# A change to a kernel

A Trainium2 kernel in raw Bass. Each change is traced through the code before it is run; then its result is given, and at the end why.

## The inputs

From the reference program:

~~~python
D_MODEL = 1024
BATCH = 1
SEQ = 1024
DEPTH = 1
N_META = 16
CHUNK = 128
Q_BLOCK = 128
PAD = CHUNK - N_META
D_SSD = 2 * D_MODEL
SSD_HEAD_DIM = 64
H_SSD = D_SSD // SSD_HEAD_DIM
SSD_GROUPS = 4
D_STATE = 128
CONV_K = 4
CONV_DIM = D_SSD + 2 * SSD_GROUPS * D_STATE
H_ATT = 16
ATT_HEAD_DIM = 64
D_ATT = H_ATT * ATT_HEAD_DIM
N_COLS = D_SSD + CONV_DIM + H_SSD + D_ATT + 3 * D_ATT + H_ATT + 2 * D_MODEL
EPS = 1e-6
PLE_DIM = 256
HEAD_DIM = 64
DIFF_HEADS = 4
DIFF_QK = 2 * HEAD_DIM
DIFF_V = 2 * HEAD_DIM
DIFF_WIDTH = DIFF_HEADS * DIFF_V
DIL_HEADS = 8
DIL_WIDTH = DIL_HEADS * HEAD_DIM
DIL_PATTERNS = ((128, 1), (512, 4), (2048, 16))
MIX_WIDTH = DIFF_WIDTH + DIL_WIDTH
NORM_EPS = 1e-6
MASK_VALUE = -1e30
IN_SPLIT_SIZES = (
    DIFF_HEADS * DIFF_QK,
    DIFF_HEADS * DIFF_QK,
    DIFF_WIDTH,
    DIL_WIDTH,
    DIL_WIDTH,
    DIL_WIDTH,
    MIX_WIDTH,
)
IN_WIDTH = sum(IN_SPLIT_SIZES)
_drawn_inputs = setup_inputs
def setup_inputs(seed=0):
    out = dict(first_inputs(seed))
    for name, value in second_inputs(seed + 1).items():
        if name != "x":
            out[name + "_2"] = value
    return out
def setup_inputs(seed=0):
    import zlib
    import numpy as np
    out = dict(_drawn_inputs(seed))
    spreads = {}
    factors = {'mix_norm_g_2': 6.635,
     'diff_q_norm_g_2': 8.0,
     'diff_k_norm_g_2': 8.0,
     'lambda_q1_2': 6.07,
     'lambda_k1_2': 4.399,
     'lambda_k2_2': 3.909,
     'diff_sub_norm_g_2': 8.0,
     'dil_q_norm_g_2': 8.0,
     'dil_k_norm_g_2': 8.0,
     'ple_norm_g_2': 8.0}
    for name, (base, spread) in spreads.items():
        noise = np.random.default_rng([zlib.crc32(name.encode()), seed]).standard_normal(out[name].shape)
        drawn = base * np.exp(spread * noise) if base else spread * noise
        out[name] = __import__('jax').numpy.asarray(drawn.astype(out[name].dtype))
    for name, factor in factors.items():
        out[name] = (out[name] * factor).astype(out[name].dtype)
    return out
~~~

## The kernel

This version passes the check below. Parts that the changes do not touch are left out, as marked.

~~~python
import concourse.bass as bass
from concourse import mybir
from contextlib import ExitStack
import math
F32 = mybir.dt.float32
F32R = mybir.dt.float32r
BF16 = mybir.dt.bfloat16
ALU = mybir.AluOpType
ACT = mybir.ActivationFunctionType
P = 128
D = 1024
T = 1024
META = 16
L = META + T
KT = D // P
# ... lines 16 to 21 left out
THIRDS = [(0, 348), (348, 696), (696, 1040)]
EARLY = 4
HALVES = [(META, META + 512), (META + 512, L)]
# ... lines 25 to 55 left out
def gemm_k(nc, out, w_hi, w_lo, a_hi, a_lo, k, kk=KT, first=True, final=True):
    nc.tensor.matmul(out, w_hi[:, k], a_hi, start=(k == 0 and first), stop=False)
    nc.tensor.matmul(out, w_hi[:, k], a_lo, start=False, stop=False)
    return nc.tensor.matmul(out, w_lo[:, k], a_hi, start=False, stop=(k == kk - 1 and final))
def gemm(nc, out, w_hi, w_lo, a_hi, a_lo, kk=KT):
    for k in range(kk):
        last = gemm_k(nc, out, w_hi, w_lo, a_hi(k), a_lo(k), k, kk)
# ... lines 63 to 66 left out
class Weights:
    def __init__(self, nc, ctx, src):
        self.nc, self.src, self.base = nc, src, -2
        self.raw = ctx.enter_context(nc.sbuf_tensor("w_raw", [P, 2, KT, P], F32))
        self.hi = ctx.enter_context(nc.sbuf_tensor("w_hi", [P, 2, KT, P], F32R))
        self.lo = ctx.enter_context(nc.sbuf_tensor("w_lo", [P, 2, KT, P], F32R))
        s = lambda n: ctx.enter_context(nc.semaphore("w_" + n))
        self.loaded = [s("loaded0"), s("loaded1")]
# ... lines 75 to 78 left out
        self.used = s("used")
# ... lines 80 to 82 left out
    def load(self, eng, i, per, n, row=None):
        m = i * per + (self.base + n + 2)
        eng.wait_ge(self.raw_free, m + 1)
        src = self.src[bass.ds(m if row is None else row, 1)].rearrange("a p k -> (a p) k")
        eng.dma_start(self.raw[:, n % 2].rearrange("p k n -> p (k n)"), src).then_inc(self.loaded[n % 2], 16)
    def split(self, eng, i, per, n):
        m = i * per + (self.base + n + 2)
        r = n % 2
        eng.wait_ge(self.loaded[r], i * (8 * per) + 8 * (self.base + n - r + 2) + 16)
        eng.wait_ge(self.used, m + 1)
        eng.sem_inc(self.turns, 1)
        self.nc.gpsimd.tensor_scalar(self.hi[:, r], self.raw[:, r], 1.0, 1.0, ALU.mult, ALU.mult).then_inc(self.hi_done, 1)
        eng.wait_ge(self.hi_done, m + 1)
        self.nc.gpsimd.tensor_tensor(self.lo[:, r], self.raw[:, r], self.hi[:, r].bitcast(F32),
                                     ALU.subtract).then_inc(self.ready, 1)
        eng.wait_ge(self.ready, m + 1)
        eng.sem_inc(self.raw_free, 1)
# ... lines 100 to 104 left out
def lead_phase(nc, K, xT, gain, u_hi, u_lo):
    NCH = CH + 1
    with ExitStack() as ctx:
# ... lines 108 to 114 left out
        turned, copied, squared, rooted, inverted, diag_ok, spread, scaled, hi_ok, lo_ok = (s(n) for n in
            ["turned", "copied", "squared", "rooted", "inverted", "diag", "spread", "scaled", "hi", "lo"])
        block = ctx.enter_context(nc.Block())
        ps = K.psum
# ... lines 119 to 221 left out
def ssd_phase(nc, K, u_hi, u_lo, sm):
    NCH, NP = CH + 1, 6 * 3
    with ExitStack() as ctx:
        sb = lambda n, sh, dt=F32: ctx.enter_context(nc.sbuf_tensor(n, sh, dt))
        W = K.W
# ... lines 227 to 230 left out
        feats = sb("conv_out", [P, 6, L])
# ... lines 232 to 235 left out
        sq = sb("squares", [P, 2, T])
# ... lines 237 to 244 left out
        y_ok, st_ok = s("y"), s("states")
        xdt_ok, cb_ok, seg_ok, m_ok = s("xdt"), s("cb"), s("seg"), s("m")
# ... lines 247 to 253 stand in the diff
        B = {n: tok(i, SM) for i, n in enumerate(["raw", "v", "e", "w", "l", "q", "t", "sp"])}
        adt, alast = tok(8, SSD_H), zf[:, NCH * SM * 8 + NCH * SSD_H:NCH * SM * 8 + 2 * NCH * SSD_H].rearrange("p (c n) -> p c n", c=NCH)
        row = lambda t, i: t[:, :, :, :].rearrange("p s h l -> p (s h l)")[0:SM, L * i:L * i + L]
        rows, ncT, eh, el = row(seg, 0), row(seg, 1), row(cd, 0), row(cd, 1)
        onesL = sq[:, :, :].rearrange("p a t -> p (a t)")[0:SM, 0:L]
        F = slice(SSD_H, SM)
        whi, wlo = sb("wdf_hi", [P, KT, SM], F32R), sb("wdf_lo", [P, KT, SM], F32R)
# ... lines 261 to 267 stand in the diff
            ["adt", "cum_mm", "combined", "back_mm", "back", "diff", "small"])
        fill_mm, fill_ok, fill_st = s("gate_mm"), s("gate_copied"), s("gate_stored")
        nc_ok, eh_ok, el_ok, acs_out, st = d("nc"), d("ech_hi"), d("ech_lo"), d("acs_out"), d("stored")
        block = ctx.enter_context(nc.Block())
        ps = K.psum
        bank = lambda n, w=512: ps[:, 512 * n:512 * n + w]
# ... lines 274 to 276 left out
        def groups(eng, one):
            for g in range(GROUPS):
# ... lines 279 to 286 stand in the diff
            for g in range(GROUPS):
                for n in range(10):
                    W.load(sp, g, 10, n)
                    if g == 0 and n == 5:
                        sp.wait_ge(back_ok, 2)
                        sp.dma_start(K.s["acs"], rows[0:SSD_H, META:L]).then_inc(acs_out, 16)
# ... lines 293 to 299 left out
            for i in range(EARLY):
                W.load(sp, GROUPS - 1, 10, 10 + i)
            sp.wait_ge(stored, 64 * GROUPS + 16)
# ... lines 303 to 309 stand in the diff
            W.split(pool, 0, 0, -1)
            for g in range(GROUPS):
                for n in range(6):
                    W.split(pool, g, 10, n)
                if g == 0:
                    pool.wait_ge(sm_ok, 1)
                for c in range(8):
                    Lc = META if c == 0 else P
# ... lines 318 to 322 left out
                    if c % 2 == 1:
                        W.split(pool, g, 10, 6 + c // 2)
            for i in range(EARLY - 2):
# ... lines 326 to 334 stand in the diff
                    if t >= 1:
                        pe.wait_ge(raw_ok, g * NP + 3 * t + j - 2)
                    if (g, t, j) == (0, 5, 2):
# ... lines 338 to 346 stand in the diff
                pe.wait_ge(w_split, 1)
                for j, (a, b) in enumerate(THIRDS):
                    gemm(nc, ps[0:SM, 512 * (3 + j):512 * (3 + j) + b - a], whi, wlo,
                         lambda k: u_hi[:, k, a:b], lambda k: u_lo[:, k, a:b]).then_inc(rows_mm, 1)
# ... lines 351 to 371 left out
            def one(g, more):
                for t in range(1, 6):
# ... lines 374 to 378 left out
                    if g == 0 and t == 4:
# ... lines 380 to 386 stand in the diff
                    if c >= 1:
                        pe.wait_ge(xdt_ok, g * 9 + c)
                    for f in range(4):
                        last = nc.tensor.transpose(ps[0:n, 1024 + P * f:1024 + P * f + P], feats[:, f, a:b], K.ident[:, :])
# ... lines 391 to 393 left out
                    if c >= 2:
                        pe.wait_ge(cb_ok, g * 8 + c - 1)
                    if c <= 7:
                        last = nc.tensor.transpose(ps[0:n, 1536:1536 + P], feats[:, 4, a:b], K.ident[:, :])
# ... lines 398 to 402 left out
                def zunit(u):
# ... lines 404 to 411 left out
                    gemm(nc, bank(0), W.hi[:, t % 2], W.lo[:, t % 2],
                         lambda k: u_hi[:, k, a:b], lambda k: u_lo[:, k, a:b]).then_inc(zproj, 1)
# ... lines 414 to 454 left out
                if more:
# ... lines 456 to 470 stand in the diff
        def _(act):
            act.sem_inc(rooted, 2)
# ... lines 473 to 477 left out
            def take(g, t):
                act.wait_ge(conv_ok, g * 6 + t + 1)
                for j, (a, b) in enumerate(THIRDS):
                    act.wait_ge(proj_ok, g * NP + 3 * t + j + 1)
                    if j == 2:
                        act.sem_inc(W.used, 1)
                    src = bank(6 + j if (g, t) == (0, 0) and j < 2 else 3 * (t % 2) + j, b - a)
                    nc.scalar.activation(raw[:, t % 2, 3 + a:3 + b], src, ACT.Copy).then_inc(raw_ok, 1)
            def one(g, more):
                def silu(t):
                    act.wait_ge(conv_ok, g * 6 + t + 3)
                    nc.scalar.activation(feats[:, t], feats[:, t], ACT.Silu).then_inc(silu_ok, 1)
# ... lines 490 to 509 left out
                for t in range(1, 6):
# ... lines 511 to 524 left out
                    elif t == 4:
                        act.wait_ge(back_mm, 1)
                        nc.scalar.activation(rows[:, META:L], ps[0:SM, 3072:4096], ACT.Copy).then_inc(back_ok, 1)
                        nc.scalar.activation(rows[:, 0:META], ps[0:SM, 512 * 5 + 400:512 * 5 + 400 + META], ACT.Copy).then_inc(back_ok, 1)
# ... lines 529 to 554 left out
                    nc.scalar.activation(z[:, f], z[:, f], ACT.Silu).then_inc(zsilu, 1)
                for f in range(4):
# ... lines 557 to 565 stand in the diff
                        if h == 1:
                            act.sem_inc(W.used, 1)
                        nc.scalar.activation(z[:, i, 512 * h:512 * h + 512], bank(2 * i + h), ACT.Copy).then_inc(fill_ok, 1)
                    act.wait_ge(fill_ok, 2 * i + 2)
# ... lines 570 to 576 stand in the diff
                if not more:
                    early_gate(1)
# ... lines 579 to 585 stand in the diff
            for j, (a, b) in enumerate(THIRDS):
                act.wait_ge(rows_mm, j + 1)
# ... lines 588 to 590 left out
        def _(dve):
# ... lines 592 to 595 left out
            sc = Chain(dve, dchn)
            def softplus():
                raw_, v, e, w, l, q, t, sp = (B[n] for n in ("raw", "v", "e", "w", "l", "q", "t", "sp"))
                dve.wait_ge(K.kept, 16 * KT)
                sc.link(nc.vector.memset(raw_, 0.0))
# ... lines 601 to 607 stand in the diff
                dve.wait_ge(exped, 1)
                ts(w, e, 1.0, None, ALU.add).then_inc(one_ok, 1)
                dve.wait_ge(one_ok, 1)
                sc.link(ts(t, w, -1.0, 1e-30, ALU.add, ALU.max))
# ... lines 612 to 617 left out
                sc.link(tt(t, t, q, ALU.add))
# ... lines 619 to 649 left out
            for g in range(GROUPS):
# ... lines 651 to 686 left out
                def decay_c(d):
# ... lines 688 to 690 left out
                    tt(cd[:, d % 3], cd[:, d % 3], feats[:, 5, a:b].unsqueeze(1).to_broadcast([P, HG, P]), ALU.mult).then_inc(cd_ok, 1)
                def mask(d):
                    dve.wait_ge(bturn, g * 9 + d + 1)
                    tt(cb[:, d % 2], ps[:, 1664:1664 + P], K.tri[:, :], ALU.mult).then_inc(cb_ok, 1)
                    dve.wait_ge(cb_ok, g * 8 + d)
                    dve.wait_ge(exp_ok, g * 8 + d)
                    tt(seg[:, d % 3], seg[:, d % 3], cb[:, d % 2].unsqueeze(1).to_broadcast([P, HG, P]), ALU.mult).then_inc(m_ok, 1)
                def carry(c):
# ... lines 699 to 704 left out
                        dve.wait_ge(y_ok, g * 8 + c - 1)
                    ch.link(tt(heads(state[:, c % 2]), heads(state[:, (c - 1) % 2]),
# ... lines 707 to 712 stand in the diff
                    for f in range(4):
                        last = stt(feats[:, f, a:b], feats[:, f, a:b], par[:, g, 30 + f:31 + f],
                                   ps[:, 512 * y_bank(c) + P * f:512 * y_bank(c) + P * (f + 1)], ALU.mult, ALU.add)
# ... lines 716 to 743 left out
                skip(8)
                dve.wait_ge(y1_ok, g * 8 + 8)
# ... lines 746 to 751 stand in the diff
                for f in range(4):
                    stt(feats[:, f, META:L], feats[:, f, META:L], par[:, g, 34 + f:35 + f], rms[:, :], ALU.mult, ALU.mult).then_inc(yf_ok, 1)
                dve.wait_ge(yf_ok, g * 4 + 4)
                assert ch.n == ch.per, ch.n
def ssd_out_phase(nc, K, u_hi, u_lo, res, late):
    NY = 16
    with ExitStack() as ctx:
        sb = lambda n, sh, dt=F32: ctx.enter_context(nc.sbuf_tensor(n, sh, dt))
        W = K.W
        yraw = sb("yo_raw", [P, NY, 512])
# ... lines 762 to 764 left out
        hi_ok, lo_ok, done, copied, stored = s("hi"), s("lo"), s("done"), s("copied"), K.pssd_st
# ... lines 766 to 768 left out
        ps = K.psum
# ... lines 770 to 772 left out
        def _(sp):
            for h in range(2):
                for k in range(NY):
                    W.load(sp, h, NY, k)
            sp.wait_ge(gate_st, 32)
        @block.gpsimd
        def _(pool):
# ... lines 780 to 786 stand in the diff
            W.wait(pe, 0, NY, -1)
            for h, (a, b) in enumerate(HALVES):
                gemm(nc, gate_bank(1, h), W.hi[:, 1], W.lo[:, 1], lambda k: u_hi[:, k, a:b], lambda k: u_lo[:, k, a:b]).then_inc(gate_mm, 1)
            for h in range(2):
                for f in range(8):
                    pe.wait_ge(copied, h * 8 + f + 1)
                    for p in range(2):
                        W.wait(pe, h, NY, 2 * f + p)
                        for k in range(KT):
                            if f == 0:
                                pe.wait_ge(lo_ok, h * NY + 8 * p + k + 1)
# ... lines 798 to 801 left out
        def _(act):
# ... lines 803 to 807 left out
            def split(h, k):
                act.wait_ge(y_in[k // 4], 16 * h + 16)
                nc.scalar.activation(y_hi[:, k], yraw[:, k], ACT.Copy).then_inc(hi_ok, 1)
            def release(n):
                act.wait_ge(done, n + 1)
                act.sem_inc(W.used, 1)
# ... lines 814 to 865 left out
def fox_phase(nc, K, u_hi, u_lo, fm):
# ... lines 867 to 897 left out
    with ExitStack() as ctx:
        sb = lambda n, sh, dt=F32: ctx.enter_context(nc.sbuf_tensor(n, sh, dt))
        W = K.W
# ... lines 901 to 919 left out
        stored = [s("stored0"), s("stored1")]
        carried, cleared = s("carried"), s("cleared")
        block = ctx.enter_context(nc.Block())
        ps = K.psum
# ... lines 924 to 933 left out
        def _(sp):
            def lines(g, r):
                for j in range(2):
                    src = nc_src[g, j:j + 1] if isinstance(g, int) else nc_src[bass.ds(g, 1), j]
                    sp.dma_start(ncb[:, j], src.to_broadcast([P, L])).then_inc(nc_in, 16)
# ... lines 939 to 947 left out
            def section(i, q):
# ... lines 949 to 952 left out
                for n in range(2, 4):
                    W.load(sp, i, 8, 4 + 4 * q + n)
# ... lines 955 to 958 left out
            for r in range(2):
                sp.wait_ge(K.pssd_st[r], 16 * 8)
# ... lines 961 to 966 stand in the diff
        def passes(one):
# ... lines 968 to 1226 left out
        def _(dve):
            def low(p, r, u):
                a, b = cols[u]
                dve.wait_ge(proj_act, index(p, u) + 1)
                hi, lo = ((q_hi, q_lo) if tile[u] == 0 else (k_hi, k_lo))
# ... lines 1232 to 1316 left out
def merge_phase(nc, K, u_hi, u_lo, fm, h_hi, h_lo):
    with ExitStack() as ctx:
        sb = lambda n, sh, dt=F32: ctx.enter_context(nc.sbuf_tensor(n, sh, dt))
        W = K.W
# ... lines 1321 to 1327 left out
        b_in, unit, sig_ok, g1_ok, g2_ok, gm, m_ok = s("bin"), s("unit"), s("sig"), s("g1"), s("g2"), s("gm"), s("m")
        stored = [s("stored0"), s("stored1")]
# ... lines 1330 to 1334 left out
        FULL = KT - EARLY // 2
        units_to = lambda f: 6 * min(f, FULL) + 2 * max(f - FULL, 0)
        out_bank = lambda f: 0 if f == KT - 1 else 2048
        block = ctx.enter_context(nc.Block())
        ps = K.psum
        def store(act, f):
            act.wait_ge(m_ok, f + 1)
            act.dma_start(K.s["merged"][f], pssd[:, f % 2]).then_inc(stored[f % 2], 16)
            if f + 2 < KT:
                act.wait_ge(stored[f % 2], 16 * (f // 2 + 1))
                act.dma_start(pssd[:, f % 2], K.s["pssd"][f + 2]).then_inc(p_in[f % 2], 16)
        @block.sync
        def _(sp):
            sp.dma_start(bias[:, :], K.d["gate_bias"]).then_inc(b_in, 16)
            for n in range(3 * KT - EARLY):
                W.load(sp, 0, 0, n)
# ... lines 1351 to 1359 stand in the diff
            for f in range(KT):
                for n in range(3) if f < FULL else [2]:
# ... lines 1362 to 1372 left out
                    for h in range(2):
                        if n < 2:
                            act_hi = lambda k: u_hi[:, k, META + 512 * h:META + 512 * (h + 1)]
                            act_lo = lambda k: u_lo[:, k, META + 512 * h:META + 512 * (h + 1)]
# ... lines 1377 to 1380 left out
                        gemm(nc, ps[:, o:o + 512], wh, wl, act_hi, act_lo).then_inc(unit, 1)
            for u in range(2):
                W.wait(pe, 0, 0, 3 * KT - EARLY + u)
# ... lines 1384 to 1390 stand in the diff
                nc.scalar.activation(h_hi[:, k, 0:512], head(k), ACT.Copy).then_inc(mh_ok, 1)
# ... lines 1392 to 1408 left out
            for f in range(KT):
                for n in range(2):
                    for h in range(2):
                        if f < FULL:
                            act.wait_ge(unit, 6 * f + 2 * n + h + 1)
                            if h == 1:
                                act.sem_inc(W.used, 1)
# ... lines 1416 to 1423 left out
                if f == KT - 2:
# ... lines 1425 to 1428 left out
                    act.wait_ge(unit, 6 * FULL - 2)
# ... lines 1430 to 1435 left out
                    high(7)
                act.wait_ge(unit, units_to(f + 1))
                act.sem_inc(W.used, 1)
            store(act, KT - 1)
            for f in (KT - 2, KT - 1):
                act.wait_ge(stored[f % 2], 64)
        @block.vector
        def _(dve):
# ... lines 1444 to 1455 left out
            def low(k):
                dve.wait_ge(mh_ok, k + 1)
                nc.vector.tensor_tensor(h_lo[:, k, 0:512], head(k), h_hi[:, k, 0:512].bitcast(F32), ALU.subtract).then_inc(ml_ok, 1)
            for f in range(KT):
# ... lines 1460 to 1467 left out
                for h in range(2):
                    c = slice(512 * h, 512 * (h + 1))
                    dve.wait_ge(unit, units_to(f + 1) - 1 + h)
# ... lines 1471 to 1480 left out
def post_phase(nc, K, a_hi, a_lo, o1, x1, row_of):
    UNITS = 2 * KT
# ... lines 1483 to 1487 left out
    with ExitStack() as ctx:
        sb = lambda n, sh, dt=F32: ctx.enter_context(nc.sbuf_tensor("o_" + n, sh, dt))
        W = K.W
        raw, o0, x0 = sb("raw", [P, KT, 512]), sb("first", [P, KT, 512]), sb("x", [P, KT, 512])
        sq, sqx, un, rs = sb("sq", [P, 2, 512]), sb("sqx", [P, 4, 512]), sb("un", [P, 2, 512]), sb("rs", [P, 512])
# ... lines 1493 to 1497 left out
        hi_ok, lo_ok, unit, copied, squared, summed = (s(n) for n in ["hi", "lo", "unit", "copied", "squared", "summed"])
        rooted, inverted, scaled, added, sqx_ok, sumx = (s(n) for n in ["rooted", "inverted", "scaled", "added", "sqx", "sumx"])
        un_ok, h_hi, h_lo, kept = s("un"), s("h_hi"), s("h_lo"), s("kept")
        block = ctx.enter_context(nc.Block())
        ps = K.psum
        bank = lambda n: ps[:, 512 * n:512 * n + 512]
        OUT, SUM0, SUMX, SUM1 = 6, 2, 3, 0
# ... lines 1505 to 1512 stand in the diff
            for k in range(KT):
                sp.dma_start(raw[:, k], K.s["merged"][k][:, SECOND]).then_inc(m_in[k], 16)
            for n in range(2, 4):
                W.load(sp, 0, 0, n, row_of(n + 2))
            for k in range(KT):
                sp.dma_start(x1(k), K.s["xT"][k][:, SECOND]).then_inc(x1_in, 16)
            for n in range(4, UNITS):
                W.load(sp, 0, 0, n, row_of(n + 2))
# ... lines 1521 to 1531 stand in the diff
            def total(u):
                pe.wait_ge(squared, u + 1)
                nc.tensor.matmul(bank(SUM1 if u // KT else SUM0), K.ones[:, :], sq[:, u % 2], start=(u % KT == 0), stop=(u % KT == KT - 1)).then_inc(summed, 1)
            def total_x(k):
                pe.wait_ge(sqx_ok, k + 1)
                nc.tensor.matmul(bank(SUMX), K.ones[:, :], sqx[:, k % 4], start=(k == 0), stop=(k == KT - 1)).then_inc(sumx, 1)
            pe.sem_inc(unit, 2)
            for u in range(2, UNITS):
# ... lines 1540 to 1549 left out
                last.then_inc(unit, 1)
# ... lines 1551 to 1558 left out
        def _(act):
# ... lines 1560 to 1562 left out
            def root(n, src):
                nc.scalar.activation(rs[:, :], src, ACT.Sqrt, scale=1.0 / D, bias=K.eps[:, 0:1]).then_inc(rooted, 1)
            for u in range(UNITS):
# ... lines 1566 to 1574 left out
                for k in squares_in.get(u, []):
                    act.wait_ge(added, k + 1)
                    least(act, sumx, k - 3)
                    nc.scalar.activation(sqx[:, k % 4], x0[:, k], ACT.Square).then_inc(sqx_ok, 1)
                if u == 13:
                    act.wait_ge(sumx, KT)
                    root(1, bank(SUMX))
                for k in highs_in.get(u, []):
# ... lines 1583 to 1589 stand in the diff
                nc.scalar.activation(o1(f) if u // KT else o0[:, f], bank(OUT + u % 2), ACT.Identity, scale=gain_o[:, f:f + 1]).then_inc(copied, 1)
        @block.vector
        def _(dve):
# ... lines 1593 to 1596 left out
            def invert(n):
                dve.wait_ge(rooted, n + 1)
                nc.vector.reciprocal(rs[:, :], rs[:, :]).then_inc(inverted, 1)
                dve.wait_ge(inverted, n + 1)
            def split(k):
                dve.wait_ge(h_hi, k + 1)
                tt(a_lo[:, k, FIRST], un[:, k % 2], a_hi[:, k, FIRST].bitcast(F32), ALU.subtract).then_inc(h_lo, 1)
# ... lines 1604 to 1629 left out
def mixers_phase(nc, K, u_hi, u_lo, strips, pt, S, o1, x1, row_of):
    PASSES, DIFF, U, SPAN = 8, 4, 16, 2 * T - P
# ... lines 1632 to 1684 left out
    with ExitStack() as ctx:
        sb = lambda n, sh, dt=F32: ctx.enter_context(nc.sbuf_tensor("a_" + n, sh, dt))
        W = K.W
# ... lines 1688 to 1691 left out
        sq, un = sb("sq", [P, 2, 512]), sb("un", [P, 2, 512])
# ... lines 1693 to 1700 left out
        gfull, gfree, sfull, sfree = s("proj_full"), s("proj_free"), s("small_full"), s("small_free")
        sq_ok, rs_ok, rs_c, un_ok, hi_ok, lo_ok = s("squared"), s("rs"), s("rs_chain"), s("scaled"), s("hi"), s("lo")
# ... lines 1703 to 1707 left out
        stored = [s(f"stored{i}") for i in range(3)]
# ... lines 1709 to 1711 left out
        ps = K.psum
# ... lines 1713 to 1746 left out
        def _(sp):
# ... lines 1748 to 1757 left out
            def store(p, h):
                n = 2 * p + h
                sp.wait_ge(y_ok, n + 1)
                sp.dma_start(K.s["mix"][p][:, 512 * h:512 * h + 512], zT[:, n % 3]).then_inc(stored[n % 3], 16)
            def load(n):
                W.load(sp, 0, 0, n, row_of(n + 2))
            def keep(ks):
# ... lines 1765 to 1772 stand in the diff
            load(3)
            keep(range(3, KT))
            for n in range(4, 9):
                load(n)
            for p in range(PASSES):
                q = p + 1
                if p == LAST:
                    sp.wait_ge(gfull, 8 * PASSES)
# ... lines 1781 to 1791 left out
                if p == LAST:
                    for k in range(LAST):
# ... lines 1794 to 1797 left out
                        sp.wait_ge(stored[2 * k % 3], 16 * (2 * k // 3) + 16)
                        sp.dma_start(mixed(k), K.s["mix"][k][:, 0:512]).then_inc(mix_in[k % 2], 16)
                if q < PASSES:
                    load(4 * q + 6)
                    load(4 * q + 7)
# ... lines 1803 to 1808 stand in the diff
        @block.gpsimd
        def _(pool):
            def split_rows(q, g):
                c = number_of(q, g)
                if g in (GK0, GK1):
                    at = slice(512 * g, 512 * g + 512)
                    hi, lo = k_hi[:, q % 2, at], k_lo[:, q % 2, at]
                    least(pool, st_ok, 16 * (q - 1))
                else:
                    n = 2 * q + g - GQ0
                    hi, lo = q_hi[:, n % 3], q_lo[:, n % 3]
                    least(pool, st_ok, 16 * (q - 1) + (8 if g == GQ1 else 0))
                pool.wait_ge(un_ok, c + 1)
                nc.gpsimd.tensor_copy(hi, un[:, c % 2]).then_inc(hi_ok, 1)
                pool.wait_ge(hi_ok, c + 1)
                nc.gpsimd.tensor_tensor(lo, un[:, c % 2], hi.bitcast(F32), ALU.subtract).then_inc(lo_ok, 1)
            opening = {1: 0, 2: 1, 3: 2, 4: 3, 5: 4, 7: 5, 9: 6}
            for p in range(-1, PASSES):
                q = p + 1
                for x in range(U):
                    if q < PASSES and x in normed_at(q):
                        split_rows(q, normed_at(q)[x])
                    if p < 0:
                        if x in opening:
                            W.split(pool, 0, 0, opening[x])
                    elif x == 0:
                        W.split(pool, 0, 0, 4 * p + 7)
                    elif x in (4, 8, 12) and q < PASSES:
                        W.split(pool, 0, 0, 4 * q + 3 + x // 4)
            pool.wait_ge(w_got, 16)
            pw4 = pw.rearrange("p (b c) -> p b c", b=4)
# ... lines 1840 to 1845 stand in the diff
                n = 8 * q + place(q, g)
                a = 512 * (g % 2)
                if k == 0:
                    least(pe, gfree, n - 1)
                    if q == 0 or g % 2 == 0:
                        W.wait(pe, 0, 0, tile_of(q, g))
                if n == KT // 2:
                    pe.wait_ge(lox_ok, k + 1)
                w = tile_of(q, g) % 2
                last = gemm_k(nc, gbank(n), W.hi[:, w], W.lo[:, w], u_hi[:, k, a:a + 512], u_lo[:, k, a:a + 512], k)
                if k == KT - 1:
                    last.then_inc(gfull, 1)
            def extra(it):
# ... lines 1859 to 1866 left out
                if kind == "S":
                    pe.wait_ge(sq_ok, number_of(q, g) + 1)
# ... lines 1869 to 1952 left out
            for p in range(-1, PASSES):
                q = p + 1
                for x in range(U):
                    X = nexts(p, x)
# ... lines 1957 to 1967 left out
                    for n, (g, k) in enumerate(gemms):
# ... lines 1969 to 1972 left out
                        for j in totals_x.get((x, n + 1), []) if p < 0 else []:
                            pe.wait_ge(sqx_ok, j + 1)
                            nc.tensor.matmul(ps[:, 512:1024], K.ones[:, :], sqx(j), start=(j == 0), stop=(j == KT - 1)).then_inc(sumx, 1)
# ... lines 1976 to 1991 left out
            for u in range(2):
                W.wait(pe, 0, 0, 36 + u)
# ... lines 1994 to 2000 stand in the diff
                n = 8 * q + place(q, g)
                act.wait_ge(gfull, n + 1)
                if ends_tile(q, g):
                    act.sem_inc(W.used, 1)
                if g <= GQ1:
                    c = number_of(q, g)
                    least(act, un_ok, c - 1)
                    nc.scalar.activation(sq[:, c % 2], gbank(n), ACT.Square).then_inc(sq_ok, 1)
# ... lines 2009 to 2131 left out
            for p in range(-1, PASSES):
                q = p + 1
                for x in range(U):
                    X = nexts(p, x)
# ... lines 2136 to 2173 left out
            serve(("D", PASSES - 1, 1))
            for n in range(13, 2 * KT):
                take_ple(n)
            for f in range(2):
                act.wait_ge(ple_st[f], 64)
        @block.vector
        def _(dve):
            tt, stt = nc.vector.tensor_tensor, nc.vector.scalar_tensor_tensor
            def low_p(k):
                for h in range(2):
                    dve.wait_ge(p_hi_ok, 2 * k + h + 1)
                    tt(p_lo(k, h), ps[:, GB + 512 * h:GB + 512 * h + 512], p_hi(k, h).bitcast(F32), ALU.subtract).then_inc(p_lo_ok, 1)
            def low_mix(k):
                dve.wait_ge(mix_hi, k + 1)
                tt(u_lo[:, k, 0:512], mixed(k), u_hi[:, k, 0:512].bitcast(F32), ALU.subtract).then_inc(mix_lo, 1)
            def add(X):
# ... lines 2190 to 2196 left out
                tt(pt[:, X % 3], ps[:, score_bank(X):score_bank(X) + 1024].rearrange("p (j c) -> p j c", j=2), strip, ALU.add).then_inc(add_ok, 1)
            def scale(q, g):
# ... lines 2199 to 2204 left out
                stt(un[:, c % 2], un[:, c % 2], gain, sq[:, c % 2], ALU.mult, ALU.mult).then_inc(rs_c, 1)
                dve.wait_ge(step_ok, roots[it] + 1)
                dve.wait_ge(rs_c, c + 1)
                stt(un[:, c % 2], ms(it), 1.5, un[:, c % 2], ALU.add, ALU.mult).then_inc(un_ok, 1)
# ... lines 2209 to 2316 left out
            for p in range(-1, PASSES):
                q = p + 1
                for x in range(U):
                    X = nexts(p, x)
# ... lines 2321 to 2353 left out
def tail_phase(nc, K, xr, a_hi, a_lo):
    UNITS = 2 * KT
    roots_of = {1: [0, 1], 2: [2, 3], 3: [4, 5], 4: [6, 7]}
    half_of = lambda u: slice(512 * (u // KT), 512 * (u // KT) + 512)
    with ExitStack() as ctx:
        sb = lambda n, sh, dt=F32: ctx.enter_context(nc.sbuf_tensor("t_" + n, sh, dt))
        W = K.W
        raw = sb("raw", [P, KT, 512])
        sq, un, rs = sb("sq", [P, 2, 512]), sb("un", [P, 2, 512]), sb("rs", [P, 512])
# ... lines 2363 to 2367 left out
        hi_ok, lo_ok, unit, added, squared, summed = (s(n) for n in ["hi", "lo", "unit", "added", "squared", "summed"])
        rooted, inverted, scaled, r_hi, r_lo = (s(n) for n in ["rooted", "inverted", "scaled", "r_hi", "r_lo"])
        gate_mm, sig_ok, prod_ok, sum_ok, turned, copied = (s(n) for n in
            ["gate_mm", "sig", "prod", "sum", "turned", "copied"])
        stored = [s(f"stored{i}") for i in range(4)]
        block = ctx.enter_context(nc.Block())
        ps = K.psum
        GAIN = K.gains[:, 3 * KT:4 * KT]
        bank = lambda n: ps[:, 512 * n:512 * n + 512]
# ... lines 2377 to 2379 left out
        row_of = lambda c: W.row + c % KT + KT * (c // UNITS)
        @block.sync
        def _(sp):
# ... lines 2383 to 2387 left out
                    sp.dma_start(xr[:, :, 512:T], K.s["xT"].rearrange("k p t -> p k t")[:, :, 512:T]).then_inc(x1_in, 16)
# ... lines 2389 to 2396 stand in the diff
                sp.dma_start(raw[:, k], K.s["mix"][k][:, 512:T]).then_inc(mix_in[k], 16)
            back(1)
            for n in range(3, 2 * UNITS - 2):
                W.load(sp, 0, 0, n, row_of(n + 2))
                if 4 <= n < 4 + KT:
                    sp.dma_start(ple[:, n - 4], K.s["ple"][n - 4]).then_inc(ple_in[(n - 4) % 2], 16)
                if n >= UNITS + 3:
                    store(n - UNITS - 3)
            for v in range(UNITS - 5, UNITS):
                store(v)
            for i in range(4):
# ... lines 2408 to 2414 stand in the diff
            def total(u):
                pe.wait_ge(squared, u + 1)
                nc.tensor.matmul(bank(SUM + u // KT), K.ones[:, :], sq[:, u % 2], start=(u % KT == 0), stop=(u % KT == KT - 1)).then_inc(summed, 1)
# ... lines 2418 to 2424 left out
            pe.sem_inc(unit, 2)
            for u in range(2, UNITS):
# ... lines 2427 to 2433 left out
                last.then_inc(unit, 1)
# ... lines 2435 to 2437 left out
            for v in range(UNITS):
                f, c = v % KT, half_of(v)
                W.wait(pe, 0, 0, UNITS + v)
                if v < 2:
                    pe.wait_ge(added, UNITS - 1 + v)
# ... lines 2443 to 2455 left out
        def _(act):
# ... lines 2457 to 2459 left out
            def root(h):
                act.wait_ge(summed, KT * h + KT)
                least(act, scaled, KT * h)
                nc.scalar.activation(rs[:, :], bank(SUM + h), ACT.Sqrt, scale=1.0 / D, bias=K.eps[:, 0:1]).then_inc(rooted, 1)
# ... lines 2464 to 2466 left out
            def back(v):
                act.wait_ge(turned, v + 1)
                least(act, stored[v % 4], 16 * (v // 4))
                nc.scalar.activation(raw[:, v % 4], bank(TURN + v % 2), ACT.Copy).then_inc(copied, 1)
            for u in range(UNITS):
# ... lines 2472 to 2475 left out
                    root(0)
# ... lines 2477 to 2483 stand in the diff
            act.wait_ge(lo_ok, KT)
            for v in range(UNITS):
# ... lines 2486 to 2490 left out
                act.sem_inc(W.used, 1)
# ... lines 2492 to 2497 left out
        def _(dve):
# ... lines 2499 to 2502 left out
            def invert(h):
                dve.wait_ge(rooted, h + 1)
# ... lines 2505 to 2535 left out
def program(nc, d, s):
    K = Kernel(d, s)
    with ExitStack() as top:
        sb = lambda n, sh, dt=F32: top.enter_context(nc.sbuf_tensor(n, sh, dt))
        K.psum = top.enter_context(nc.psum_tensor("psum", [P, 4096], F32))
        K.ident, K.ones = sb("ident", [P, P]), sb("ones", [P, P])
        K.eps = sb("eps", [P, 1])
        K.pairs = sb("pairs", [P, P])
        K.neglam, K.outgain = sb("neglam", [P, 1]), sb("outgain", [P, 1])
        K.gains = sb("gains", [P, 4 * KT])
        K.W = Weights(nc, top, K.d["w_all"])
        uh = sb("u_h", [P, 2 * KT * L], F32R)
        u_hi, u_lo = (uh[:, i * KT * L:(i + 1) * KT * L].rearrange("p (k t) -> p k t", k=KT) for i in range(2))
        h_hi, h_lo = (uh[:, i * KT * T:(i + 1) * KT * T].rearrange("p (k t) -> p k t", k=KT) for i in range(2))
        K.kept = top.enter_context(nc.semaphore("xT_kept"))
        K.pssd_st = [top.enter_context(nc.semaphore(f"pssd_stored{r}")) for r in range(2)]
# ... lines 2552 to 2606 left out
    I = {k: np.asarray(v) for k, v in inputs.items()}
# ... lines 2608 to 2679 left out
~~~

## The check

Each version is built for the chip and then run in the instruction-level simulator with its race detector on. The run must end, and the outputs must be finite and agree with the reference within bounds. A version can fail by a data race, a semaphore race, a deadlock, NaN or inf, wrong values, a read of memory that it has not written, or a refusal by the build. The simulator fills memory that was never written with NaN and refuses most reads of bytes that still belong to an earlier tile.

## Change 1, to the kernel above

~~~diff
--- before.py
+++ after.py
@@ -247,7 +247,7 @@
         rowexp_ok, cd_ok = s("rowexp"), s("c_decay")
         h_ok, y1_ok = s("h"), s("y1")
         b_ok, exp_ok, xst_ok = s("btok"), s("exp"), s("xst")
-        u_ok, sq_ok, norm_sum, rooted, yf_ok, stored = s("u"), s("sq"), s("normsum"), s("rooted"), s("yf"), s("stored")
+        u_ok, sq_ok, paired, norm_sum, rooted, yf_ok, stored = s("u"), s("sq"), s("paired"), s("normsum"), s("rooted"), s("yf"), s("stored")
         dchain = s("dve_chain")
         zf = z[:, :, :].rearrange("p f t -> p (f t)")
         tok = lambda i, w: zf[:, NCH * SM * i:NCH * SM * i + NCH * w].rearrange("p (c n) -> p c n", c=NCH)
@@ -261,7 +261,7 @@
         wraw = rms[:, 0:KT * SM].rearrange("p (k n) -> p k n", k=KT)
         brow, sgn, arow, aneg = rms[:, 512:512 + SM], rms[:, 576:576 + SM], rms[:, 640:640 + SSD_H], rms[:, 704:704 + SSD_H]
         d = lambda n: semaphore(nc, ctx, "dtf_" + n)
-        w_in, w_hi, w_split, dchn = d("loaded"), d("whigh"), d("wsplit"), d("dve")
+        w_in, wdf_in, w_hi, w_split, dchn = d("loaded"), d("wdf_loaded"), d("whigh"), d("wsplit"), d("dve")
         rows_mm, rows_ok, tok_mm, abs_ok, one_ok, exped, logged, aexp = (d(n) for n in
             ["rows_mm", "rows", "tok_mm", "abs", "one_plus", "exped", "logged", "a_exp"])
         adt_ok, cum_mm, comb_ok, back_mm, back_ok, diff_ok, sm_ok = (d(n) for n in
@@ -279,8 +279,8 @@
                 one(g, g + 1 < GROUPS)
         @block.sync
         def _(sp):
+            sp.dma_start(wraw, K.d["wdf"]).then_inc(wdf_in, 16)
             sp.dma_start(par[:, :, :], K.d["conv_par"]).then_inc(par_in, 16)
-            sp.dma_start(wraw, K.d["wdf"]).then_inc(w_in, 16)
             sp.dma_start(brow, K.d["dtf_bias"].to_broadcast([P, SM])).then_inc(w_in, 16)
             sp.dma_start(arow, K.d["a_log"].to_broadcast([P, SSD_H])).then_inc(w_in, 16)
             sp.sem_inc(stored, 16)
@@ -303,7 +303,7 @@
             sp.wait_ge(fill_st, 16 * (EARLY - 2))
         @block.gpsimd
         def _(pool):
-            pool.wait_ge(w_in, 48)
+            pool.wait_ge(wdf_in, 16)
             nc.gpsimd.tensor_copy(whi[:, :, :], wraw).then_inc(w_hi, 1)
             pool.wait_ge(w_hi, 1)
             nc.gpsimd.tensor_tensor(wlo[:, :, :], wraw, whi[:, :, :].bitcast(F32), ALU.subtract).then_inc(w_split, 1)
@@ -326,9 +326,10 @@
                 W.split(pool, GROUPS - 1, 10, 10 + i)
         @block.tensor
         def _(pe):
-            def project(g, t):
+            def project(g, t, js=range(3)):
                 W.wait(pe, g, 10, t)
-                for j, (a, b) in enumerate(THIRDS):
+                for j in js:
+                    a, b = THIRDS[j]
                     if (g, t) == (0, 0) and j < 2:
                         pe.sem_inc(proj_ok, 1)
                         continue
@@ -338,9 +339,10 @@
                         pe.wait_ge(back_ok, 2)
                     gemm(nc, bank(3 * (t % 2) + j, b - a), W.hi[:, t % 2], W.lo[:, t % 2],
                          lambda k: u_hi[:, k, a:b], lambda k: u_lo[:, k, a:b]).then_inc(proj_ok, 1)
-            def early_gate(i):
+            def early_gate(i, hs=(0, 1)):
                 W.wait(pe, GROUPS - 1, 10, 10 + i)
-                for h, (a, b) in enumerate(HALVES):
+                for h in hs:
+                    a, b = HALVES[h]
                     gemm(nc, bank(2 * i + h), W.hi[:, i % 2], W.lo[:, i % 2],
                          lambda k: u_hi[:, k, a:b], lambda k: u_lo[:, k, a:b]).then_inc(fill_mm, 1)
             def project_rows():
@@ -380,7 +382,7 @@
                         cumulate()
                     if g == 0 and t == 5:
                         turn_back()
-                    project(g, t)
+                    project(g, t, (1, 2) if g and t == 1 else range(3))
                 def front(c):
                     a, b = chunk_cols(c)
                     n = b - a
@@ -456,15 +458,20 @@
                     project(g + 1, 0)
                 else:
                     early_gate(0)
-                for f in range(4):
-                    pe.wait_ge(sq_ok, g * 4 + f + 1)
+                for i in range(2):
+                    if i == 1 and more:
+                        pe.wait_ge(cb_ok, g * 8 + 8)
+                        project(g + 1, 1, (0,))
+                    elif i == 1:
+                        early_gate(1, (0,))
+                    pe.wait_ge(paired, g * 2 + i + 1)
                     for h in range(2):
-                        last = nc.tensor.matmul(bank(7 - h), K.ones[:, :], sq[:, f % 2, 512 * h:512 * (h + 1)],
-                                                start=(f == 0), stop=(f == 3))
+                        last = nc.tensor.matmul(bank(7 - h), K.ones[:, :], sq[:, i, 512 * h:512 * (h + 1)],
+                                                start=(i == 0), stop=(i == 1))
                     last.then_inc(norm_sum, 1)
                 if not more:
                     for i in range(1, EARLY - 1):
-                        early_gate(i)
+                        early_gate(i, (1,) if i == 1 else (0, 1))
             project(0, 0)
             groups(pe, one)
         @block.scalar
@@ -557,9 +564,11 @@
                     if f == 2 and more:
                         take(g + 1, 0)
                     act.wait_ge(u_ok, g * 4 + f + 1)
-                    if f >= 2:
-                        act.wait_ge(norm_sum, g * 4 + f - 1)
-                    nc.scalar.activation(sq[:, f % 2], feats[:, f, META:L], ACT.Square).then_inc(sq_ok, 1)
+                    if f == 2:
+                        act.wait_ge(paired, g * 2 + 1)
+                    if f == 3:
+                        act.wait_ge(norm_sum, g * 2 + 1)
+                    nc.scalar.activation(sq[:, (0, 1, 1, 0)[f]], feats[:, f, META:L], ACT.Square).then_inc(sq_ok, 1)
                 def early_gate(i):
                     for h in range(2):
                         act.wait_ge(fill_mm, 2 * i + h + 1)
@@ -570,7 +579,7 @@
                     act.dma_start(K.s["gates"][i], z[:, i]).then_inc(fill_st, 16)
                 if not more:
                     early_gate(0)
-                act.wait_ge(norm_sum, g * 4 + 4)
+                act.wait_ge(norm_sum, g * 2 + 2)
                 for h in range(2):
                     nc.scalar.activation(rms[:, 512 * h:512 * (h + 1)], bank(7 - h), ACT.Sqrt, scale=1.0 / 512,
                                          bias=K.eps[:, 0:1]).then_inc(rooted, 1)
@@ -579,7 +588,7 @@
                 for f in range(4):
                     act.wait_ge(yf_ok, g * 4 + f + 1)
                     act.dma_start(y_dst[g, f], feats[:, f, META:L]).then_inc(stored, 16)
-            act.wait_ge(w_in, 48)
+            act.wait_ge(w_in, 32)
             nc.scalar.activation(aneg, arow, ACT.Exp).then_inc(aexp, 1)
             take(0, 0)
             act.wait_ge(K.kept, 16 * KT)
@@ -601,7 +610,7 @@
                 dve.wait_ge(tok_mm, 1)
                 nc.vector.tensor_copy(raw_[0:META, 0, :], ps[0:META, 3072:3072 + SM])
                 sc.link(nc.vector.tensor_copy(raw_[:, 1:, :], ps[:, 3072 + SM:3072 + SM * NCH].rearrange("p (c n) -> p c n", n=SM)))
-                dve.wait_ge(w_in, 48)
+                dve.wait_ge(w_in, 32)
                 sc.link(tt(v, raw_, brow.unsqueeze(1).to_broadcast([P, NCH, SM]), ALU.add))
                 sc.link(tt(v, v, sgn.unsqueeze(1).to_broadcast([P, NCH, SM]), ALU.mult))
                 stt(e, v, -1.0, v, ALU.mult, ALU.max).then_inc(abs_ok, 1)
@@ -707,6 +716,9 @@
                                sm[:, g, 3, c].unsqueeze(2).to_broadcast([P, HG, 64]), ALU.mult))
                     dve.wait_ge(st_ok, g * 8 + c + 1)
                     tt(state[:, c % 2], state[:, c % 2], bank(7), ALU.add).then_inc(h_ok, 1)
+                def pair(i):
+                    dve.wait_ge(sq_ok, g * 4 + 2 * i + 2)
+                    tt(sq[:, i], sq[:, i], sq[:, 1 - i], ALU.add).then_inc(paired, 1)
                 def skip(c):
                     a, b = chunk_cols(c)
                     dve.wait_ge(y_ok, g * 8 + c)
@@ -746,6 +758,9 @@
                 for f in range(4):
                     dve.wait_ge(zsilu, g * 4 + f + 1)
                     tt(feats[:, f, META:L], feats[:, f, META:L], z[:, f], ALU.mult).then_inc(u_ok, 1)
+                    if f == 2:
+                        pair(0)
+                pair(1)
                 dve.wait_ge(rooted, g * 2 + 4)
                 ch.link(nc.vector.reciprocal(rms[:, :], rms[:, :]))
                 dve.wait_ge(sq_ok, g * 4 + 4)
@@ -780,7 +795,7 @@
             for n in (-2, -1):
                 W.split(pool, 0, NY, n)
             for h in range(2):
-                for n in range(NY):
+                for n in range(NY - h):
                     W.split(pool, h, NY, n)
         @block.tensor
         def _(pe):
@@ -961,6 +976,7 @@
                 sp.wait_ge(stored[r], 16 * PAIRS + 16 - 16 * r)
         @block.gpsimd
         def _(pool):
+            W.split(pool, 0, 4, -1)
             for h in range(PAIRS):
                 for n in range(4):
                     W.split(pool, h, 4, n)
@@ -1351,9 +1367,11 @@
                 if n == 4:
                     sp.wait_ge(last_ok, 3)
                     sp.dma_start(early[:, :, :], K.s["gates"].rearrange("i p t -> p i t")).then_inc(early_in, 16)
+            for n in range(2):
+                W.load(sp, 0, 0, 3 * KT - EARLY + n)
         @block.gpsimd
         def _(pool):
-            for n in range(3 * KT - EARLY):
+            for n in range(3 * KT - EARLY + 1):
                 W.split(pool, 0, 0, n)
         @block.tensor
         def _(pe):
@@ -1384,7 +1402,9 @@
                 for k in range(KT):
                     if u == 0:
                         pe.wait_ge(ml_ok, k + 1)
-                    gemm_k(nc, ps[:, 3072 + 512 * u:3584 + 512 * u], W.hi[:, u], W.lo[:, u], h_hi[:, k, 0:512], h_lo[:, k, 0:512], k)
+                    last = gemm_k(nc, ps[:, 3072 + 512 * u:3584 + 512 * u], W.hi[:, u], W.lo[:, u], h_hi[:, k, 0:512], h_lo[:, k, 0:512], k)
+                if u == 0:
+                    last.then_inc(W.used, 1)
         @block.scalar
         def _(act):
             def high(k):
@@ -1505,8 +1525,6 @@
         gain_o, gain_h = K.gains[:, KT:2 * KT], K.gains[:, 2 * KT:3 * KT]
         @block.sync
         def _(sp):
-            for n in range(2):
-                W.load(sp, 0, 0, n, row_of(n + 2))
             sp.dma_start(x0[:, :, :], K.s["xT"].rearrange("k p t -> p k t")[:, :, FIRST]).then_inc(x0_in, 16)
             sp.dma_start(lam[:, :, :].rearrange("p a b -> p (a b)"), K.d["lambdas"].to_broadcast([P, 256])).then_inc(lam_in, 16)
             sp.dma_start(par[:, :], K.d["par_diff"]).then_inc(lam_in, 16)
@@ -1521,11 +1539,13 @@
                 for k in squares_in.get(n - 1, []):
                     sp.wait_ge(added, k + 1)
                     sp.dma_start(K.s["xT"][k][:, FIRST], x0[:, k]).then_inc(kept, 16)
+            for n in range(UNITS, UNITS + 2):
+                W.load(sp, 0, 0, n, row_of(n + 2))
             sp.wait_ge(x1_in, 16 * KT)
             sp.wait_ge(kept, 16 * KT)
         @block.gpsimd
         def _(pool):
-            for n in range(UNITS):
+            for n in range(1, UNITS):
                 W.split(pool, 0, 0, n)
         @block.tensor
         def _(pe):
@@ -1583,7 +1603,8 @@
                     act.wait_ge(un_ok, k + 1)
                     nc.scalar.activation(a_hi[:, k, FIRST], un[:, k % 2], ACT.Copy).then_inc(h_hi, 1)
                 act.wait_ge(unit, u + 1)
-                act.sem_inc(W.used, 1)
+                if u >= 1:
+                    act.sem_inc(W.used, 1)
                 least(act, summed, u - 1)
                 nc.scalar.activation(sq[:, u % 2], bank(OUT + u % 2), ACT.Square).then_inc(squared, 1)
                 f = u % KT
@@ -1765,8 +1786,6 @@
                 for k in ks:
                     sp.wait_ge(addx_ok, k + 1)
                     sp.dma_start(K.s["xT"][k][:, 512:T], x1(k)).then_inc(kept, 16)
-            load(0)
-            load(1)
             load_strips(0)
             load(2)
             keep(range(3))
@@ -1803,6 +1822,8 @@
                 store(p, 0)
                 if q + 1 < PASSES:
                     load(4 * q + 8)
+            load(36)
+            load(37)
             store(PASSES - 1, 1)
             for i in range(3):
                 sp.wait_ge(stored[i], 16 * len(range(i, 2 * PASSES, 3)))
@@ -1840,6 +1861,7 @@
             nc.gpsimd.tensor_copy(pw_hi, pw4).then_inc(w_hi_ok, 1)
             pool.wait_ge(w_hi_ok, 1)
             nc.gpsimd.tensor_tensor(pw_lo, pw4, pw_hi.bitcast(F32), ALU.subtract).then_inc(w_lo_ok, 1)
+            W.split(pool, 0, 0, 36)
         @block.tensor
         def _(pe):
             def project(q, g, k):
@@ -1994,7 +2016,9 @@
                 for k in range(KT):
                     if u == 0:
                         pe.wait_ge(mix_lo, k + 1)
-                    gemm_k(nc, ps[:, 512 * u:512 * u + 512], W.hi[:, u], W.lo[:, u], u_hi[:, k, 0:512], u_lo[:, k, 0:512], k)
+                    last = gemm_k(nc, ps[:, 512 * u:512 * u + 512], W.hi[:, u], W.lo[:, u], u_hi[:, k, 0:512], u_lo[:, k, 0:512], k)
+                if u == 0:
+                    last.then_inc(W.used, 1)
         @block.scalar
         def _(act):
             def empty(q, g):
@@ -2389,8 +2413,6 @@
             def store(v):
                 sp.wait_ge(copied, v + 1)
                 sp.dma_start(out[v % KT, v // KT], raw[:, v % 4].rearrange("p (c n) -> p c n", n=P)).then_inc(stored[v % 4], 16)
-            for n in range(2):
-                W.load(sp, 0, 0, n, row_of(n + 2))
             back(0)
             W.load(sp, 0, 0, 2, row_of(4))
             for k in range(KT):
@@ -2408,7 +2430,7 @@
                 sp.wait_ge(stored[i], 64)
         @block.gpsimd
         def _(pool):
-            for n in range(2 * UNITS - 2):
+            for n in range(1, 2 * UNITS - 2):
                 W.split(pool, 0, 0, n)
         @block.tensor
         def _(pe):
@@ -2477,7 +2499,8 @@
                 for k in roots_of.get(u - KT - 1, []):
                     normed_high(0, k)
                 act.wait_ge(unit, u + 1)
-                act.sem_inc(W.used, 1)
+                if u >= 1:
+                    act.sem_inc(W.used, 1)
                 act.wait_ge(added, u + 1)
                 least(act, summed, u - 1)
                 nc.scalar.activation(sq[:, u % 2], xr[:, u % KT, half_of(u)], ACT.Square).then_inc(squared, 1)
~~~

### Trace

1. Hunks in order, no judgement.
 - ssd: semaphores `paired` and `wdf_in`; the `wraw` DMA moves to `wdf_in`, and `w_in` waits drop to 32.
 - ssd PE: `project` and `early_gate` take parts. Bank 3 (`project(g+1,1,(0,))`) or bank 2 (`early_gate(1,(0,))`) is written between the two norm sums.
 - ssd ACT/DVE: `sq` slots become 0,1,1,0. `pair` adds on DVE. `norm_sum` counts 2 per group.
 - ssd_out/fox: the last split moves from ssd_out to fox.
 - merge: loads 20 and 21, split 20, and an increment of `W.used` by PE after u=0.
 - post: loads 0,1 and split 0 go, loads 16,17 are added, ACT skips `used` at u=0.
 - mixers and tail: the same shape, with loads 36,37, split 36 and a PE increment.

2. Could `wraw` be read early? There is one DMA on `wdf_in`, and Pool waits 16, the full count. `brow` and `arow` make 32 on `w_in`; ACT and DVE wait 32. Both totals are complete sums, so neither wait can pass on a partial landing.

3. Do the `sq` slots hold, g=0?
 - ACT writes f=0 to slot 0 and f=1 to slot 1 (`sq_ok` 2).
 - DVE issues `pair(0)` after u(2), waits 2, and writes slot 0; `paired` becomes 1.
 - ACT f=2 waits `paired` 1, then writes slot 1, whose old data was read by the pair.
 - PE i=0 reads slot 0; `norm_sum` becomes 1. ACT f=3 waits for it, then writes slot 0.
 - `pair(1)` waits `sq_ok` 4, writes slot 1; `paired` becomes 2; PE i=1 reads slot 1.
 - Group 1's f=0 writes slot 0 after ACT's `act.wait_ge(norm_sum, g * 2 + 2)`, which follows `pair(1)`. At g=3 the values are 14, 16, 7, 8.
 The sum of four squares is complete, and each overwrite has its wait.

4. Does this cycle? ACT at f=2 runs `take(g+1,0)`, needing `proj_ok` from `project(g+1,0)`, which PE issues before the first `paired` wait. DVE makes u(2) before `pair(0)`, and `pair(0)` needs only squares 0 and 1. Square 3 needs PE i=0, which needs `paired` 1. The extra project needs `raw_ok` 18(g+1)+1, given by the first third of `take(g,5)`, before ACT's square 2. No cycle in these lines.

5. Is bank 3 free for `project(g + 1, 1, (0,))`? It held the transpose at 1536 and the product at 1664. PE waits `cb_ok` g*8+8, so all eight masks have read it. Next group `project(g, t, (1, 2))` supplies the rest, so `proj_ok` stays in order j=0,1,2, and `used` still rises at j==2. Bank 2 for `early_gate(1,(0,))` follows the `paired` wait of i=0, which follows `skip(8)`, hence the use of the last chunk. `fill_mm` order stays 1..6. The remaining users of banks 2 and 3 in left-out lines cannot be checked.

6. Is the pair legal on DVE? Both inputs and the output are fp32 SBUF on 128 partitions starting at 0. The quadrant rule in the Trainium skill's VectorE page is met.

7. The moved split of ssd_out. A wait index n matches split n-2: post loads n with `row_of(n + 2)` while its PE starts at u=2. ssd_out items reach index 15 at h=1, that is split 13, so splits 14 and 15 belong to fox. Omitting (1,15) and doing `W.split(pool, 0, 4, -1)` first in fox gives the same m. For n=-1, r=1 and the `loaded` wait is 8*base+16, the odd slot's count at m=base+1 for even base. Fox item 1 therefore gets its split, in order before n=0.

8. Rows. Merge load 20 uses the default row m; the removed post load used `row_of(2)`. Post's `row_of` is defined in left-out lines; items 0,1 already came with default rows, so consecutive rows agree. Post loads 16,17 and mixers 36,37 depend on unseen `row_of` too. No fault is shown.

9. `W.used` counts in merge. A split of m waits m+1. In-phase ACT increments are 3 per f for six f, then 1 for each of two: 20, for items 0..19. Split 19 has m = base+21 and waits base+22, meaning 20 in-phase increments, all of ACT's. Split 20 waits base+23: 21 increments, ACT's 20 and the new PE one. The sum at split 20 is sound, as it needs every one. Post's ACT starting at u>=1 keeps the total.

10. Can split 19 be met by another set? The new increment is `last.then_inc(W.used, 1)` for u=0. Is it ordered after ACT's twentieth? PE's u=0 needs item 20 (split 18) and `ml_ok` 8. `ml_ok` 8 comes from DVE's `low(7)`, which waits `mh_ok` 8, from ACT's `high(7)`. The printed ACT lines run:
 `high(7)`
 `act.wait_ge(unit, units_to(f + 1))`
 `act.sem_inc(W.used, 1)`
 So the last ACT increment (f=7) stands after `high(7)`. Nothing PE waits on in u=0 comes after it: PE's lines between `W.wait` and the matmuls are wholly printed, with only the `ml_ok` wait.

11. Is there some other path, through `unit`? PE finishes item 19 and raises `unit` to 40; ACT's wait reads that. This orders PE's item 19 before ACT's increment, not ACT's increment before PE's u=0 end. Split 18 needs only 19 increments, so item 20 can be ready without the twentieth. Split 19 serves u=1, so u=0 does not wait for it.

12. Consequence: with 19 from ACT and one from PE, Pool's split 19 wait of 20 passes without ACT's twentieth; on another schedule ACT's supplies it. Two engines' increments, unordered with each other, can meet one wait. The bytes stay safe, since PE's in-order matmuls have finished item 19, so no data race follows. Before the change ACT alone raised `used` here.

13. Same pattern in mixers? Split 35 needs 36 ACT releases. PE's increment follows `mix_lo` 8, from `mixed(k)` work at p==LAST, after SP's `gfull` 64 and after stores of outputs that depend on those projections. ACT's release comes in `empty` before its read of the bank, so a path exists through the outputs; the deciding lines are partly left out. In post and tail ACT alone increments.

14. Weighing: the ssd rework, the deferred split and the counts hold in the printed lines. The fault standing is merge's `W.used`, where PE's increment for item 20 and ACT's last one are unordered and both can meet Pool's split 19 wait. On likely timing ACT arrives first and values stay right, so wrong values or a hang are not expected; the detector should name a semaphore race. Unseen row functions are a smaller risk.

Verdict before the run: it fails with a semaphore race (chance of passing: 30 in 100).

### Result

The version failed with a semaphore race.

~~~text
SemaphoreRace: PE (I-17014) increments semaphore 106:w_used from 130 to 131 and is not ordered after Pool (I-15964)'s wait for it >= 130, which can be met by Activation (I-17241) (incremented it to 130) and also by this update: on hardware the wait may pass after either.
~~~

## Trying a fix

Step 12 found it: PE's `last.then_inc(W.used, 1)` for u=0 is the message's 130 to 131, and Activation's twentieth release meets Pool's split 19 wait for 130. The repair counts at u=1, behind `W.wait` for split 19; mixers gets the same guard.

~~~diff
--- before.py
+++ after.py
@@ -1404,6 +1404,6 @@
                         pe.wait_ge(ml_ok, k + 1)
                     last = gemm_k(nc, ps[:, 3072 + 512 * u:3584 + 512 * u], W.hi[:, u], W.lo[:, u], h_hi[:, k, 0:512], h_lo[:, k, 0:512], k)
-                if u == 0:
-                    last.then_inc(W.used, 1)
+                    if (u, k) == (1, 0):
+                        last.then_inc(W.used, 1)
         @block.scalar
         def _(act):
@@ -2018,6 +2018,6 @@
                         pe.wait_ge(mix_lo, k + 1)
                     last = gemm_k(nc, ps[:, 512 * u:512 * u + 512], W.hi[:, u], W.lo[:, u], u_hi[:, k, 0:512], u_lo[:, k, 0:512], k)
-                if u == 0:
-                    last.then_inc(W.used, 1)
+                    if (u, k) == (1, 0):
+                        last.then_inc(W.used, 1)
         @block.scalar
         def _(act):
~~~

Split 19 likely signals PE through `W.wait` only after Pool's wait has passed, so the moved increment follows that wait. It also completes after all u=0 matmuls, so split 20 may overwrite slot 0. The total stays one per phase, and split 19 needs nothing from u=1, so no cycle arises. The remaining risk is a later fault in the mixers or tail handover, whose row functions are partly left out. Chance of passing: 82 in 100.

The patched version passed the check.

The run confirms that the merge race is gone; the patched version was not run on a chip. The order rests on the left-out body of `W.wait`. The patch orders PE's increment after the wait that did not count it; split 20 now also waits until the three matmuls of u=1 at k=0 are complete. The mixers hunk was not tested alone, so neither its need nor its effect is proven. Outside merge and mixers, the printed lines show no engine newly added to `W.used`.

## Why change 1 failed

An increment that a wait did not count is safe when ordered after that wait, or after the increments it counted. PE's increment at u=0 is ordered after neither Pool's wait for 130 nor ACT's twentieth increment. Before the change, in the printed lines of merge, ACT alone raised `W.used`, in its own order. The Trainium skill's TensorE page says matmuls complete in program order, so PE's increment at item 20 also proves item 19 done: for this pair only the checker objects. No chip run shows it.

The trace in hindsight. The forecast was right, and for the real cause. Steps 10 to 12 decided it. The counts recount correctly, as does `unit` at 40 after item 19. The trace gave no number for the base; the message's 130 implies 108.

One step is false. Step 1 says "mixers and tail: the same shape, with loads 36,37, split 36 and a PE increment". Tail adds no load, split or PE increment. It drops two loads and starts its splits and releases at 1.

Step 13 on mixers rested on left-out lines, and the message leaves it open; the patched version moves that increment too, so its pass does not settle it. Steps 5 and 8 rested on left-out lines, on bank users and on `row_of`; the pass suggests that neither hides a fault in the simulator.

To carry over. When a change adds an increment from a second engine to a counting semaphore, check, for each wait that does not count the new increment, that it is ordered after that wait or after the increments that the wait counts. If it is ordered after neither and can meet the wait in place of an increment that the wait counts, it is a semaphore race, even where the bytes are safe.
